# A change to a kernel

A Trainium2 kernel in Tile. Each change is traced through the code before it is run; then its result is given, and at the end why.

## The inputs

From the reference program:

~~~python
D_MODEL = 1024
BATCH = 1
SEQ = 512
DEPTH = 1
CTX_LEN = 256
GRID_W = 64
MIX_WIDTH = D_MODEL
FOURIER_WIDTH = MIX_WIDTH // 2
LRU_WIDTH = MIX_WIDTH // 2
FOURIER_HEADS = 8
FOURIER_HEAD_DIM = FOURIER_WIDTH // FOURIER_HEADS
LRU_HEADS = 8
LRU_HEAD_DIM = LRU_WIDTH // LRU_HEADS
IN_WIDTH = FOURIER_WIDTH + 2 * LRU_WIDTH
CONV_W = 4
LRU_C = 8.0
PEER_HEADS = 8
PEER_NKEYS = 128
PEER_EXPERTS = PEER_NKEYS * PEER_NKEYS
PEER_KEY_HALF = 128
PEER_TOPK = 16
PEER_CHUNK = 128
N_MOD = 6
EPS = 1e-6
kernel_name = 'hybrid_fnet_rglru_peer_block'
_drawn_inputs = setup_inputs
def setup_inputs(seed: int = 0) -> dict:
    key = jax.random.key(seed)
    ks = jax.random.split(key, 24)
    D = D_MODEL
    def nrm(k, shape, scale):
        return jax.random.normal(k, shape, jnp.float32) * scale
    u = jax.random.uniform(ks[14], (DEPTH, 2, LRU_WIDTH), jnp.float32, minval=0.9, maxval=0.999)
    a0 = u ** (1.0 / LRU_C)
    return {
        'x': nrm(ks[0], (BATCH, SEQ, D), 1.0),
        'c': nrm(ks[1], (BATCH, D), 1.0),
        'ctx': nrm(ks[2], (BATCH, CTX_LEN, D), 1.0),
        'c_ctx': nrm(ks[3], (D,), 1.0),
        'w_mod': nrm(ks[4], (DEPTH, D, N_MOD * D), 0.5 * D ** -0.5),
        'b_mod': nrm(ks[5], (DEPTH, N_MOD * D), 0.02),
        'norm1_g': 1.0 + nrm(ks[6], (DEPTH, D), 0.02),
        'w_in': nrm(ks[7], (DEPTH, D, IN_WIDTH), D ** -0.5),
        'conv_w': nrm(ks[8], (DEPTH, CONV_W, LRU_WIDTH), CONV_W ** -0.5),
        'conv_b': nrm(ks[9], (DEPTH, LRU_WIDTH), 0.02),
        'lru_w_a': nrm(ks[10], (DEPTH, 2, LRU_HEADS, LRU_HEAD_DIM, LRU_HEAD_DIM), LRU_HEAD_DIM ** -0.5),
        'lru_b_a': nrm(ks[11], (DEPTH, 2, LRU_WIDTH), 0.02),
        'lru_w_x': nrm(ks[12], (DEPTH, 2, LRU_HEADS, LRU_HEAD_DIM, LRU_HEAD_DIM), LRU_HEAD_DIM ** -0.5),
        'lru_b_x': nrm(ks[13], (DEPTH, 2, LRU_WIDTH), 0.02),
        'lru_lambda': jnp.log(a0) - jnp.log1p(-a0),
        'fourier_out_g': 1.0 + nrm(ks[15], (DEPTH, FOURIER_WIDTH), 0.02),
        'lru_out_g': 1.0 + nrm(ks[16], (DEPTH, LRU_WIDTH), 0.02),
        'w_out': nrm(ks[17], (DEPTH, MIX_WIDTH, D), MIX_WIDTH ** -0.5),
        'norm2_g': 1.0 + nrm(ks[18], (DEPTH, D), 0.02),
        'peer_w_q': nrm(ks[19], (DEPTH, D, PEER_HEADS * 2 * PEER_KEY_HALF), D ** -0.5),
        'peer_sub_keys': nrm(ks[20], (DEPTH, PEER_HEADS, 2, PEER_NKEYS, PEER_KEY_HALF), PEER_KEY_HALF ** -0.5),
        'peer_u': nrm(ks[21], (DEPTH, PEER_EXPERTS, D), D ** -0.5),
        'peer_v': nrm(ks[22], (DEPTH, PEER_EXPERTS, D), PEER_HEADS ** -0.5),
        'final_norm_g': 1.0 + nrm(ks[23], (D,), 0.02),
    }
def setup_inputs(seed=0):
    import zlib
    import numpy as np
    out = dict(_drawn_inputs(seed))
    spreads = {}
    factors = {'ctx': 3.404,
     'norm1_g': 7.05,
     'conv_b': 7.899,
     'lru_b_a': 27.992,
     'lru_b_x': 24.215,
     'fourier_out_g': 22.073,
     'lru_out_g': 53.708,
     'norm2_g': 28.134,
     'final_norm_g': 25.378}
    for name, (base, spread) in spreads.items():
        noise = np.random.default_rng([zlib.crc32(name.encode()), seed]).standard_normal(out[name].shape)
        drawn = base * np.exp(spread * noise) if base else spread * noise
        out[name] = __import__('jax').numpy.asarray(drawn.astype(out[name].dtype))
    for name, factor in factors.items():
        out[name] = (out[name] * factor).astype(out[name].dtype)
    return out
~~~

## The kernel

This version passes the check below. Parts that the changes do not touch are left out, as marked.

~~~python
import itertools
from contextlib import ExitStack
import numpy as np
import concourse.bass as bass
import concourse.tile as tile
from concourse import mybir
F32 = mybir.dt.float32
F32R = mybir.dt.float32r
F16 = mybir.dt.float16
U32 = mybir.dt.uint32
I32 = mybir.dt.int32
AF = mybir.ActivationFunctionType
ALU = mybir.AluOpType
P = 128
T = 512
C = 256
L = C + T
ND = 8
NB = 4
EPS = 1e-6
GSC = 8192.0
ROWLEN = [16, 8, 5, 4, 3, 2, 2, 2] + [1] * 8
START = [sum(ROWLEN[:r]) for r in range(16)]
NCAND = 50
TC = 16
TG = 160
TB = TG - P
QB = P // TB
TD = T - TG
NCH = TD // TC
NSP = 5
JG = 8
NG = P // JG
V_BMOD, V_N1, V_N2, V_FN, V_CW, V_CB, V_BA, V_BX, V_LAM, V_FG, V_LG, V_SEL, V_SEL2 = (
    0, 48, 56, 64, 72, 88, 92, 100, 108, 116, 120, 124, 132)
NV = 136
NBUF = 35
NACT = 20
NW = 8
RA, RV, RS = 15, 13, 11
PASSING = (2, 5)
KEPT = (2, 5, 7)
def build(tc, xT, ctxT, c2t, vecs, wm, wu, wf, wg, wgate, wo, wq, keys, u, v, urow, vrow,
# ... lines 44 to 46 left out
    V, S, G, PE = nc.vector, nc.scalar, nc.gpsimd, nc.tensor
    es = ExitStack()
    cpool = es.enter_context(tc.tile_pool(name="const", bufs=1))
    xpool = es.enter_context(tc.tile_pool(name="xres", bufs=1))
    raws = es.enter_context(tc.tile_pool(name="raw", bufs=2))
    wspl = es.enter_context(tc.tile_pool(name="wsplit", bufs=2))
    psum = es.enter_context(tc.tile_pool(name="psum", bufs=1, space=bass.MemoryType.PSUM))
    dpool = es.enter_context(tc.tile_pool(name="dram", bufs=1, space=bass.MemoryType.DRAM))
    def act(o, i, f, bias=None, scale=None, **kw):
        if bias is not None:
            kw["bias"] = bias
        if scale is not None:
            kw["scale"] = scale
        return S.activation(o, i, f, **kw)
    def after(ins, prev, why):
        if prev is not None:
            tc.add_manual_dep(ins, prev.name,
                              mybir.DependencyInfo(mybir.DependencyClass.NoSync,
                                                   mybir.DependencyReason.DATA), reason=why)
    last = [None]
    def traced():
        return nc.cur_bb.bb.instructions
    def in_order(first, engines):
        ins = traced()
        k = next(n for n in reversed(range(len(ins))) if ins[n] is first)
        prev = {}
        for i in list(ins[k:]):
            if i.engine in engines:
                after(i, prev.get(i.engine), "program order")
                prev[i.engine] = i
        return ins[-1], prev
    def hold_back(mark, engines):
        at, prev = mark
        ins = traced()
        k = next(n for n in reversed(range(len(ins))) if ins[n] is at)
        for i in list(ins[k + 1:]):
            if i.engine in engines and i.engine in prev:
                after(i, prev[i.engine], "program order")
    def tact(*a, **kw):
        ins = act(*a, **kw).ins
        after(ins, last[0], "activation table order")
        last[0] = ins
    def pst(tag="ps", n=512, dt=F32):
        return psum.tile([P, n], dt, tag=tag, name="ps_" + tag, bufs={"ps": 5, "pm": 1, "pa": 2}[tag])
    def load(ap, st="", cuts=1):
        t = raws.tile([P, 2048], F32, tag="raw" + st, name="raw")
        n = 2048 // cuts
        for c in range(cuts):
            nc.sync.dma_start(t[:, c * n:(c + 1) * n], ap[:, c * n:(c + 1) * n])
        return t
    lo_ins = [None]
    lo_by = [G]
    def split(dst, src, lo_eng=None):
        act(dst[0], src, AF.Copy)
        lo_ins[0] = (lo_eng or V).tensor_tensor(dst[1], src, dst[0].bitcast(F32), op=ALU.subtract).ins
        return dst
    def split_w(raw, h, lo_eng=None, st=""):
        return split((wspl.tile([P, 1024], F32R, tag="whi" + st, name="whi"),
                      wspl.tile([P, 1024], F32R, tag="wlo" + st, name="wlo")),
                     raw[:, h * 1024:(h + 1) * 1024], lo_eng)
    def mm3(ps, a, b, start, stop):
        PE.matmul(ps, a[0], b[0], start=start, stop=False)
        PE.matmul(ps, a[0], b[1], start=False, stop=False)
        PE.matmul(ps, a[1], b[0], start=False, stop=stop)
    def cut(pair, sl):
        return pair[0][:, sl], pair[1][:, sl]
    vec = cpool.tile([P, NV], F32, name="vec")
    first_load = nc.sync.dma_start(vec, vecs).ins
    ones = cpool.tile([P, P], F32, name="ones")
    V.memset(ones, 1.0)
    epst = cpool.tile([P, 1], F32, name="epst")
    V.memset(epst, EPS)
    mods = cpool.tile([P, 48], F32, name="mods")
    modc = cpool.tile([P, 16], F32, name="modc")
    def rsqrt(r, m, ss, n):
        tact(r, ss, AF.Abs_reciprocal_sqrt, bias=epst, scale=1.0 / n)
        V.tensor_scalar(m, ss, 1.0 / n, EPS, op0=ALU.mult, op1=ALU.add)
        V.scalar_tensor_tensor(m, m, -0.5, r, op0=ALU.mult, op1=ALU.mult)
        V.tensor_tensor(m, m, r, op=ALU.mult)
        V.scalar_tensor_tensor(r, m, 1.5, r, op0=ALU.add, op1=ALU.mult)
    px = ExitStack()
    xspool = px.enter_context(tc.tile_pool(name="xsp", bufs=1, side="right"))
    x2 = [(xpool if d in KEPT else xspool).tile([P, T], F32, name=f"x{d}") for d in range(ND)]
    rstd2 = xspool.tile([P, T], F32, name="rstd2")
    p1 = ExitStack()
    bp = p1.enter_context(tc.tile_pool(name="b", bufs=NBUF))
    p1c = p1.enter_context(tc.tile_pool(name="p1c", bufs=1))
    def bt(dt=F32, n=L):
        return bp.tile([P, n], dt, tag="b", name="b")
    def bt2(n):
        return bt(F32R, n), bt(F32R, n)
    cc = cpool.tile([P, ND, 2], F32, name="cc")
    nc.sync.dma_start(cc, c2t)
    gel2 = p1c.tile([P, 1024], F32, name="gel2")
    cc32 = cpool.tile([P, ND, 32], F32, name="cc32")
    V.memset(cc32, 0.0)
    xn = [bt() for d in range(ND)]
    rawm = {}
    def mod_load(n, st=""):
        rawm[n] = load(wm[n // 8, n % 8], st)
    for d in range(ND):
        nc.sync.dma_start(x2[d], xT[d])
    for n in range(4):
        mod_load(n, ("", "U")[n % 2])
    for d in range(ND):
        nc.sync.dma_start(xn[d][:, :C], ctxT[d])
    rawu = {0: load(wu[0], cuts=2)}
    for n in range(4, 8):
        mod_load(n, ("U", "")[n % 2])
    rawu[1] = load(wu[1], "U")
    graw = load(wgate)
    in_order(first_load, (nc.sync.engine,))
    start = traced()[-1]
    lam = vec[:, V_LAM:V_LAM + 8]
    sp, e_, s_, q_, z8, n8 = (cpool.tile([P, 8], F32, name=n) for n in ("sp", "e_", "s_", "q_", "z8", "n8"))
    tact(e_, lam, AF.Abs)
    tact(e_, e_, AF.Exp, scale=-1.0)
    sg = cpool.tile([P, ND, 2], F32, name="sg")
    tact(sg, cc, AF.Sigmoid)
    V.tensor_tensor(cc32[:, :, 0:2], cc, sg, op=ALU.mult)
    modp = {}
    def mod_mm(n):
        t = rawm.pop(n)
        if n < 8:
            m, first, final = -1 - n // 4, n % 4 == 0, n % 4 == 3
            ds = [2 * (n % 4) + j // 2 for j in range(4)]
        else:
            m, first, final = n // 8, n % 8 == 0, n % 8 == 7
            ds = [n % 8] * 4
        if first:
            modp[m] = pst("pm")
        for j in range(4):
            PE.matmul(modp[m][32 * j:32 * j + 32], cc32[:, ds[j]], t[:, j * 512:(j + 1) * 512],
                      start=first, stop=final)
    def mod_first(z):
        sb = bt(F32, 512)
        act(sb, modp[-1 - z], AF.Copy)
        pT = pst("pa", 32)
        for b in range(4):
            PE.matmul(pT[:, 4 * b:4 * b + 4], sb[:, b * P:(b + 1) * P], vec[:, V_SEL2:V_SEL2 + 4], start=True, stop=True)
        pv = pT[:, :16].rearrange("p (b j z) -> p z j b", b=4, j=2)
        o = 8 - 8 * z
        for k, mm in enumerate((mods, modc)):
            V.tensor_tensor(mm[:, o:o + 8].rearrange("p (j b) -> p j b", j=2), pv[:, k],
                            vec[:, V_BMOD + o:V_BMOD + o + 8].rearrange("p (j b) -> p j b", j=2), op=ALU.add)
    def mod_out(m):
        sb = bt(F32, 512)
        act(sb, modp[m], AF.Copy)
        pT = pst("pa", 32)
        for b in range(4):
            PE.matmul(pT[:, 8 * b:8 * b + 8], sb[:, b * P:(b + 1) * P], vec[:, V_SEL:V_SEL + 8], start=True, stop=True)
        pv = pT.rearrange("p (b j z) -> p z j b", b=4, j=4)
        sl = slice(16 * m, 16 * m + 16)
        V.tensor_tensor(mods[:, sl].rearrange("p (j b) -> p j b", j=4), pv[:, 0],
                        vec[:, V_BMOD + 16 * m:V_BMOD + 16 * m + 16].rearrange("p (j b) -> p j b", j=4), op=ALU.add)
    hx = []
    rstd = bt()
    m = bt()
    def mean_squares(src, n, ss, ds):
        for d in ds:
            sq = bt()
            act(sq[:, :n], src[d], AF.Square)
            if n == T:
                if d % 2 == 0:
                    even = sq
                    continue
                V.tensor_tensor(sq[:, :n], sq[:, :n], even[:, :n], op=ALU.add)
            PE.matmul(ss[:, :n], ones, sq[:, :n], start=(d < 2 if n == T else d == 0), stop=(d == ND - 1))
    sx, sc = slice(C, L), slice(0, C)
    ssx, ssc = pst(), pst()[:, :C]
    mean_squares(x2, T, ssx, range(ND))
    rsqrt(rstd[:, sx], m[:, sx], ssx, 1024)
    V.tensor_scalar(s_, e_, 2.0, None, op0=ALU.add)
    V.reciprocal(s_, s_)
    V.tensor_tensor(s_, s_, e_, op=ALU.mult)
    V.tensor_tensor(q_, s_, s_, op=ALU.mult)
    V.memset(sp, 1.0 / 17)
    for n in (15, 13, 11, 9, 7, 5, 3, 1):
        V.tensor_tensor(sp, sp, q_, op=ALU.mult)
        V.tensor_scalar(sp, sp, 1.0 / n, None, op0=ALU.add)
    V.tensor_tensor(sp, sp, s_, op=ALU.mult)
    V.tensor_scalar(e_, lam, -1.0, 0.0, op0=ALU.mult, op1=ALU.max)
    V.scalar_tensor_tensor(sp, sp, 2.0, e_, op0=ALU.mult, op1=ALU.add)
    V.tensor_scalar(z8, sp, 8.0, None, op0=ALU.mult)
    V.tensor_scalar(n8, sp, -8.0, None, op0=ALU.mult)
    for n in range(4):
        mod_mm(n)
    mod_first(0)
    A1 = cpool.tile([P, 2, ND], F32, name="A1")
    for z, mm in enumerate((mods, modc)):
        V.scalar_tensor_tensor(A1[:, z], mm[:, 8:16], 1.0, vec[:, V_N1:V_N1 + 8], op0=ALU.add, op1=ALU.mult)
    def hx_norm(d, z, src, sl):
        V.scalar_tensor_tensor(xn[d][:, sl], src, A1[:, z, d:d + 1], rstd[:, sl], op0=ALU.mult, op1=ALU.mult)
# ... lines 240 to 243 left out
    for d in range(ND):
        hx_norm(d, 1, xn[d][:, sc], sc)
    mod_mm(4)
    mod_mm(5)
    wpu = [split_w(rawu[0], h) for h in range(2)]
    mod_mm(6)
    mod_mm(7)
    mod_first(1)
    parts = ((sc, modc), (sx, mods))
    def hx_high(d):
        hx.append(bt2(L))
        for sl, mm in parts:
            act(hx[d][0][:, sl], xn[d][:, sl], AF.Identity, bias=mm[:, d:d + 1])
    def hx_low(d):
        for sl, mm in parts:
            V.scalar_tensor_tensor(hx[d][1][:, sl], xn[d][:, sl], mm[:, d:d + 1], hx[d][0][:, sl].bitcast(F32),
                                   op0=ALU.add, op1=ALU.subtract)
    pss0 = [(pst(), pst()) for h in range(2)]
    def u_mm(pss, wps, d):
        for h in range(2):
            a = cut(wps[h], slice(d * P, (d + 1) * P))
            mm3(pss[h][0][:, :C], a, cut(hx[d], slice(0, C)), d == 0, d == ND - 1)
            mm3(pss[h][1], a, cut(hx[d], slice(C, L)), d == 0, d == ND - 1)
# ... lines 267 to 270 left out
    wpu1 = [split_w(rawu[1], h, V, "U") for h in range(2)]
    opened = in_order(start, (PE.engine, S.engine, V.engine))
    pads = []
    for n in range(2):
        pad = p1c.tile([P, 259 + 8 * 67], F32, name=f"pad{n}")
        G.memset(pad, 0.0)
        pads.append(pad)
    def u_evac(k, psc, psx):
        pad = pads[k % 2]
        act(pad[:, 2:258], psc[:, :C], AF.Copy)
        act(pad[:, 259:].rearrange("p (r w) -> p r w", r=8)[:, :, 2:66],
            psx.rearrange("p (r w) -> p r w", r=8), AF.Copy)
    def conv(k):
        pad = pads[k % 2]
        pc = pad[:, :259]
        px = pad[:, 259:].rearrange("p (r w) -> p r w", r=8)
        y = bt()
        yc = y[:, :C]
        yx = y[:, C:].rearrange("p (r w) -> p r w", r=8)
# ... lines 290 to 301 left out
    def y_split(k):
        split(ys[k][1], ys[k][0])
# ... lines 304 to 307 left out
    def gates(k):
        w, h = k // 2, k % 2
        y, yp = ys[k]
        for dr in range(2):
            gt = []
            for g in range(2):
                o = ((dr * 2 + g) * 2 + h) * P
                a = cut(gp[w], slice(o, o + P))
                psc = pst()
                psx = pst()
                mm3(psc[:, :C], a, cut(yp, slice(0, C)), True, True)
                mm3(psx, a, cut(yp, slice(C, L)), True, True)
                r = bt()
                o = (V_BA if g == 0 else V_BX) + 4 * dr + k
                tact(r[:, :C], psc[:, :C], AF.Sigmoid, bias=vec[:, o:o + 1])
                tact(r[:, C:], psx, AF.Sigmoid, bias=vec[:, o:o + 1])
                gt.append(r)
            G.tensor_tensor(gt[1], gt[1], y, op=ALU.mult)
            rr[k, dr], xx[k, dr] = gt
    aa = {}
    def decays(ks):
        for k in ks:
            for dr in range(2):
                o = 4 * dr + k
                r = rr[k, dr]
                a = aa[k, dr] = bt()
                tact(a, r, AF.Exp, scale=n8[:, o:o + 1])
                tact(r, r, AF.Tanh, scale=z8[:, o:o + 1])
                a2 = bt()
                G.tensor_tensor(a2, a, a, op=ALU.mult)
                V.scalar_tensor_tensor(r, a2, 1.0, r, op0=ALU.add, op1=ALU.mult)
    def scans(ks):
        for k in ks:
            for dr in range(2):
                r, xi, a = rr[k, dr], xx[k, dr], aa[k, dr]
                tact(r, r, AF.Sqrt)
                V.tensor_tensor(xi, xi, r, op=ALU.mult)
                if dr == 0:
                    V.tensor_tensor_scan(r, a, xi, 0.0, op0=ALU.mult, op1=ALU.add)
                    hsum.append(r)
                else:
                    V.tensor_tensor_scan(r[:, C - 1::-1], a[:, C - 1::-1], xi[:, C - 1::-1], 0.0,
                                         op0=ALU.mult, op1=ALU.add)
                    V.tensor_tensor_scan(r[:, L - 1:C - 1:-1], a[:, L - 1:C - 1:-1], xi[:, L - 1:C - 1:-1],
                                         r[:, 0:1], op0=ALU.mult, op1=ALU.add)
                    V.tensor_tensor(hsum[-1][:, C:], hsum[-1][:, C:], r[:, C:], op=ALU.add)
    c64_sb = p1c.tile([P, 2, 2, P], F32R, name="c64_sb")
# ... lines 355 to 358 left out
    def gate_weights(k):
        w, h = k // 2, k % 2
        if h == 0:
            rawg[0] = load(wg[w], "U")
        wpg[k] = split_w(rawg[0], h, V, "U")
    def gate_branch(k):
        ps = pst("pa")
        for d in range(ND):
            mm3(ps, cut(wpg[k], slice(d * P, (d + 1) * P)), cut(hx[d], slice(C, L)), d == 0, d == ND - 1)
        t = gel2[:, k * 512:(k + 1) * 512] if k < 2 else bt(F32, 512)
        act(t, ps, AF.Copy)
        gel.append(t)
    def u_block(k):
        pss = (pst(), pst())
        for d in range(ND):
            a = cut(wpu1[k % 2], slice(d * P, (d + 1) * P))
            mm3(pss[0][:, :C], a, cut(hx[d], slice(0, C)), d == 0, d == ND - 1)
            mm3(pss[1], a, cut(hx[d], slice(C, L)), d == 0, d == ND - 1)
        u_evac(k, *pss)
    def mod_cols(w, st=""):
        mod_load(8 + w, st)
        if w:
            mod_mm(7 + w)
        if w == 8:
            mod_out(1)
    start = traced()[-1]
    u_evac(0, *pss0[0])
# ... lines 386 to 406 left out
    decays([0, 1])
    gate_branch(1)
    gate_weights(3)
    scans([0, 1])
    mod_cols(2)
    gate_branch(2)
    gates(2)
    gates(3)
    mod_cols(3)
    fps = [pst() for _ in range(4)]
    rawf = [load(wf[w]) for w in range(2)]
    def f_weights(k):
        return split_w(rawf[k // 2], k % 2)
    def f_mm(k, wp):
        for e in range(2):
            d = 2 * k + e
            b = cut(wp, slice(e * 512, (e + 1) * 512))
            for t4 in range(4):
                mm3(fps[t4], cut(hx[d], slice(C + t4 * P, C + (t4 + 1) * P)), b, d == 0, d == ND - 1)
# ... lines 426 to 436 left out
    f1 = f_weights(3)
    scans([2])
    f_mm(2, f0)
    f_mm(3, f1)
    raw = load(dft, "U")
    dsb = [split_w(raw, s, V, "U") for s in range(2)]
    rawo = [load(wo[w]) for w in range(2)]
    def out_weights(k):
        wp = split_w(rawo[k // 2], k % 2, V, ("", "U")[k // 2 % 2])
        if k % 2 and k < 4:
            rawo.append(load(wo[2 + k // 2]))
        return wp
    fs = [split(bt2(512), fps[t4]) for t4 in range(4)]
    scans([3])
    Ys = []
    def dft_seq(k):
        ps = pst()
        for s in range(2):
            for t4 in range(4):
                a = cut(fs[t4], slice(k * P, (k + 1) * P))
                mm3(ps[:, s * 256:(s + 1) * 256], a, cut(dsb[s], slice(t4 * 256, (t4 + 1) * 256)), t4 == 0, t4 == 3)
        return split(bt2(512), ps)
    def dft_head(k, ab):
# ... lines 460 to 465 left out
        Y = bt(F32, 512)
# ... lines 467 to 472 left out
    def scaled_split(src, col):
        hi, lo = bt2(512)
        act(hi, src, AF.Copy, scale=col)
        V.scalar_tensor_tensor(lo, src, col, hi.bitcast(F32), op0=ALU.mult, op1=ALU.subtract)
        return hi, lo
    def dft_out(k, Y):
        Ys.append(scaled_split(Y, vec[:, V_FG + k:V_FG + k + 1]))
    def dft_sum(k, Y):
        act(Y, Y, AF.Square)
        if k:
            G.tensor_tensor(Y0, Y0, Y, op=ALU.add)
    def rec_out(k):
        rx = hsum[k][:, C:]
        V.tensor_tensor(rx, rx, gel[k], op=ALU.mult)
        if "rx" in dbg:
            nc.sync.dma_start(dbg["rx"][k], rx)
        sq = sqr if k == 0 else bt(F32, 512)
        act(sq, rx, AF.Square)
        if k:
            G.tensor_tensor(sqr, sqr, sq, op=ALU.add)
# ... lines 493 to 519 left out
    def rec_norm(k):
        rx = hsum[k][:, C:]
        G.tensor_tensor(rx, rx, r, op=ALU.mult)
        mr.append(scaled_split(rx, vec[:, V_LG + k:V_LG + k + 1]))
    def out_mm(k, wp, ms):
        pss = []
        for e in range(2):
            ps = pst("ps")
            for c in range(NB):
                o = (e * 4 + c) * P
                mm3(ps, cut(wp, slice(o, o + P)), ms[c], c == 0, c == NB - 1)
            pss.append(ps)
        return pss
    def out_add(k, pss, r=None):
        for e in range(2):
            d = 2 * (k % 4) + e
            if r is None:
                V.scalar_tensor_tensor(x2[d], pss[e], mods[:, 16 + d:17 + d], x2[d], op0=ALU.mult, op1=ALU.add)
            else:
                t = bt(F32, 512)
                V.scalar_tensor_tensor(t, pss[e], mods[:, 16 + d:17 + d], r, op0=ALU.mult, op1=ALU.mult)
                G.tensor_tensor(x2[d], x2[d], t, op=ALU.add)
    sq2 = bt(F32, 512)
    ss2 = []
    def x2_sums(k):
        if k == 3:
            ss2.append(pst("pa"))
        for e in range(2):
            d = 2 * k + e
            sq = bt(F32, 512) if d else sq2
            act(sq, x2[d], AF.Square)
            if d == ND - 1:
                PE.matmul(ss2[0], ones, sq, start=False, stop=True)
            elif d == ND - 2:
                PE.matmul(ss2[0], ones, sq2, start=True, stop=False)
                PE.matmul(ss2[0], ones, sq, start=False, stop=False)
            elif d:
                G.tensor_tensor(sq2, sq2, sq, op=ALU.add)
    psk = {}
    for k in range(8):
        psk[k] = out_mm(k, wpo[k], Ys if k < 4 else mr)
        if k == 1:
            ssf, ssr = pst("pa"), pst("pa")
            PE.matmul(ssf, ones, Y0, start=True, stop=True)
            PE.matmul(ssr, ones, sqr, start=True, stop=True)
            rF = bt(F32, 512)
            rsqrt(rF, bt(F32, 512), ssf, 512)
            r = bt(F32, 512)
            rsqrt(r, bt(F32, 512), ssr, 512)
            out_add(0, psk[0], rF)
        if k:
# ... lines 571 to 575 left out
        if 0 < k < 3:
            rec_norm(2 * k - 2)
            rec_norm(2 * k - 1)
        if k < 7:
            mod_cols(9 + k, "U")
        if k == 5:
            raw0 = load(wq[0])
        if k == 7:
            mod_mm(23)
            mod_out(2)
        if k == 6:
            wpq = [split_w(raw0, p, V) for p in range(2)]
    x2_sums(3)
    rsqrt(rstd2, bt(F32, 512), ss2[0], 1024)
    in_order(start, (PE.engine, S.engine, V.engine))
    if "x2" in dbg:
        for d in range(ND):
            nc.sync.dma_start(dbg["x2"][d], x2[d])
    hold_back(opened, (S.engine, V.engine, PE.engine))
    p1.close()
    if "stop1" in dbg:
        for d in range(ND):
            nc.sync.dma_start(out[d], x2[d])
        es.close()
        return
    hp = es.enter_context(tc.tile_pool(name="h2", bufs=1))
    ap_ = es.enter_context(tc.tile_pool(name="acts", bufs=3))
    pt0 = ExitStack()
    tp = pt0.enter_context(tc.tile_pool(name="tmp", bufs=4))
    A2 = hp.tile([P, ND], F32, name="A2")
    V.tensor_scalar(A2, mods[:, 32:40], 1.0, None, op0=ALU.add)
    V.tensor_tensor(A2, A2, vec[:, V_N2:V_N2 + 8], op=ALU.mult)
    eyeR = hp.tile([P, P], F32R, name="eyeR")
    G.dma_start(eyeR, eye)
    def tmp():
        return tp.tile([P, T], F32, tag="sq", name="sq")
    h2 = []
    for d in range(ND):
        xn = tmp()
        hi, lo = hp.tile([P, T], F32R, name=f"h2h{d}"), hp.tile([P, T], F32R, name=f"h2l{d}")
        shift = mods[:, 24 + d:25 + d]
        V.scalar_tensor_tensor(xn, x2[d], A2[:, d:d + 1], rstd2, op0=ALU.mult, op1=ALU.mult)
        act(hi, xn, AF.Identity, bias=shift)
        V.scalar_tensor_tensor(lo, xn, shift, hi.bitcast(F32), op0=ALU.add, op1=ALU.subtract)
        h2.append((hi, lo))
    pt0.close()
    X2d = dpool.tile([ND, P, T], F32, name="X2d")
    for d in range(ND):
        if d not in KEPT:
            nc.sync.dma_start(X2d[d], x2[d])
    px.close()
    gx = tc.tile_pool(name="gx", bufs=1)
    gxp = es.enter_context(gx)
    eidx = gxp.tile([P, P], I32, name="eidx")
    gw = gxp.tile([P, P], F32, name="gw")
    dots = gxp.tile([P, P], F32, name="dots")
    eidxB = gxp.tile([P, P // QB], I32, name="eidxB")
    gwB = gxp.tile([P, P // QB], F32, name="gwB")
    dotsB = gxp.tile([P, P // QB], F32, name="dotsB")
    pt = ExitStack()
    tpool = pt.enter_context(tc.tile_pool(name="tok", bufs=1))
    pq = ExitStack()
    qp = pq.enter_context(tc.tile_pool(name="q", bufs=2))
    def transposed(n):
        return tpool.tile([P, T], F16, name=n)
    posT, i1T, i2T, ghT, glT = (transposed(n) for n in ("posT", "i1T", "i2T", "ghT", "glT"))
    M = qp.tile([P, 4, 2, 8, 16], F32, name="M", bufs=1)
    I = qp.tile([P, 4, 2, 8, 16], U32, name="I", bufs=1)
    SC = qp.tile([P, 4, 8, 16], F32, name="SC", bufs=1)
    PO = qp.tile([P, 4, 8, 16], U32, name="PO", bufs=1)
    def top16(src, n, vals, idx):
        V.max(vals[:, 0:8], src)
        V.max_index(idx[:, 0:8], vals[:, 0:8], src)
        rest = qp.tile([P, n], F32, tag=f"rest{n}", name="rest")
        V.match_replace(rest, vals[:, 0:8], src, -3.4e38)
        V.max(vals[:, 8:16], rest)
        V.max_index(idx[:, 8:16], vals[:, 8:16], rest)
    def scores(h, p, kp, qT):
        sc = qp.tile([P, T], F32, tag="sc", name="sc")
        for b in range(2):
            ps = pst().rearrange("p (t c) -> p t c", t=2)
            for t in range(2):
                a = cut(qT, slice((2 * b + t) * P, (2 * b + t + 1) * P))
                PE.matmul(ps[:, t], a[0], kp[:, p].rearrange("p c k -> p (c k)"), start=True, stop=False)
                PE.matmul(ps[:, t, :P], a[1], kp[:, p, 0], start=False, stop=True)
            sc2 = qp.tile([P, 2, 256], F32, tag="sc2", name="sc2")
            act(sc2, ps, AF.Copy)
            G.tensor_tensor(sc[:, b * 256:(b + 1) * 256].rearrange("p (t k) -> p t k", t=2),
                            sc2[:, :, :P], sc2[:, :, P:], op=ALU.add)
        for t4 in range(4):
            top16(sc[:, t4 * P:(t4 + 1) * P], P, M[:, t4, p, h], I[:, t4, p, h])
        if p == 0:
            return
        cand = qp.tile([P, 4, NCAND], F32, tag="cand", name="cand")
        s1 = M[:, :, 0, h]
        s2 = M[:, :, 1, h]
        for a in range(8):
            n = ROWLEN[a]
            V.tensor_tensor(cand[:, :, START[a]:START[a] + n], s2[:, :, 0:n],
                            s1[:, :, a:a + 1].to_broadcast([P, 4, n]), op=ALU.add)
        V.tensor_tensor(cand[:, :, 42:50], s1[:, :, 8:16], s2[:, :, 0:1].to_broadcast([P, 4, 8]), op=ALU.add)
        for t4 in range(4):
            top16(cand[:, t4], NCAND, SC[:, t4, h], PO[:, t4, h])
    def turn(n):
        return ("", "U")[n % 2]
    def act_tile():
        return ap_.tile([P, JG // 2, TD], F32, tag="act", name="act")
    def steps_a(g, lo_eng, done):
        for w in range(JG // 2):
            raw = load(u[g * (JG // 2) + w], "U" if lo_eng else turn(w))
            for h in range(2):
                wp = split_w(raw, h, lo_by[0] if lo_eng else None, "U" if lo_eng else turn(h))
# ... lines 688 to 691 left out
                if w % 2 == 0 and h == 0:
                    at = act_tile()
                act(at[:, (2 * w + h) % 4], ps[:, :TD], AF.Gelu_apprx_tanh)
                if w % 2 and h:
                    done(g, w // 2, at)
                yield
    Ad = dpool.tile([NSP, 2, P, JG // 2 * TD], F32, name="Ad")
    def spill(g, z, at):
        nc.sync.dma_start(Ad[g, z], at.rearrange("p j t -> p (j t)"))
    spilled = itertools.chain.from_iterable(steps_a(g, G, spill) for g in range(NSP))
    late = None
    for h in range(8):
        raw = load(wq[h]) if h else None
        kraw = qp.tile([P, 256], F32, tag="kraw", name="kraw")
        nc.sync.dma_start(kraw, keys[h])
        kp = qp.tile([P, 2, 2, P], F32R, tag="kp", name="kp")
        split((kp[:, :, 0], kp[:, :, 1]), kraw.rearrange("p (s k) -> p s k", s=2), G)
        for p in range(2):
# ... lines 710 to 713 left out
            qT = split((qp.tile([P, T], F32R, tag="qhi", name="qhi"),
                        qp.tile([P, T], F32R, tag="qlo", name="qlo")), ps)
            if late:
                scores(*late)
            if p:
                next(spilled)
            late = (h, p, kp, qT)
    scores(*late)
    next(spilled)
    next(spilled)
    SCv = SC.rearrange("p a h k -> p (a h) k")
    EX = qp.tile([P, 32, 16], F32, name="EX", bufs=1)
    Z = qp.tile([P, 32], F32, name="Z", bufs=1)
    V.tensor_tensor(EX, SCv, SCv[:, :, 0:1].to_broadcast([P, 32, 16]), op=ALU.subtract)
    act(EX, EX, AF.Exp)
    V.tensor_reduce(Z, EX, axis=mybir.AxisListType.X, op=ALU.add)
    V.reciprocal(Z, Z)
    V.scalar_tensor_tensor(EX, EX, GSC, Z[:, :, None].to_broadcast([P, 32, 16]), op0=ALU.mult, op1=ALU.mult)
    GH = qp.tile([P, 4, P], F16, name="GH", bufs=1)
    GL = qp.tile([P, 4, P], F16, name="GL", bufs=1)
    EXv = EX.rearrange("p (a h) k -> p a (h k)", a=4)
    V.tensor_copy(GH, EXv)
    V.tensor_tensor(GL, EXv, GH, op=ALU.subtract)
    V.tensor_copy(gw, EXv[:, 0])
    NS = P // QB
    for q in range(QB):
        nc.sync.dma_start(gwB[q * TB:(q + 1) * TB], EXv[0:TB, 1, q * NS:(q + 1) * NS])
    IH = qp.tile([P, 4, 2, P], F16, name="IH", bufs=1)
    V.tensor_copy(IH, I.rearrange("p a s h k -> p a s (h k)"))
    PH = qp.tile([P, 4, P], F16, name="PH", bufs=1)
    V.tensor_copy(PH, PO.rearrange("p a h k -> p a (h k)"))
    selt = qp.tile([P, 33, P], F16, name="selt", bufs=1)
    nc.sync.dma_start(selt, sel)
    ident = selt[:, 32]
    r1T = qp.tile([P, T], F16, name="r1T", bufs=1)
    r2T = qp.tile([P, T], F16, name="r2T", bufs=1)
    for dst, src in ((posT, lambda a: PH[:, a]), (r1T, lambda a: IH[:, a, 0]), (r2T, lambda a: IH[:, a, 1]),
                     (ghT, lambda a: GH[:, a]), (glT, lambda a: GL[:, a])):
        ps = pst()
        for a in range(4):
            PE.matmul(ps[:, a * P:(a + 1) * P], src(a), ident, start=True, stop=True)
        act(dst, ps, AF.Copy)
    def gather_idx(dst, rT, base, terms, cond, op):
        acc = pst("pm")
        n = len(terms)
        todo = []
        def add(k, t):
            PE.matmul(acc, ident, t, start=(k == 0), stop=(k == n - 1))
        for k, (c, thr) in enumerate(terms):
            if c is None:
                PE.matmul(acc, selt[:, base + k], rT, start=(k == 0), stop=(k == n - 1))
                continue
            ps = pst()
            PE.matmul(ps, selt[:, base + k], rT, start=True, stop=True)
            t = qp.tile([P, T], F16, tag="lk", name="lk", bufs=3)
            V.scalar_tensor_tensor(t, cond, float(thr), ps, op0=op, op1=ALU.mult)
# ... lines 770 to 772 left out
            if k % 4 == 3:
                next(spilled)
        for z in todo:
            add(*z)
        act(dst, acc, AF.Copy)
    gather_idx(i1T, r1T, 0, [(None, 0)] + [(1, START[a]) for a in range(1, 16)], posT, ALU.is_ge)
    bT = qp.tile([P, T], F16, name="bT", bufs=1)
    V.tensor_scalar(bT, posT, 40.0, None, op0=ALU.subtract)
    V.scalar_tensor_tensor(bT, posT, 42.0, bT, op0=ALU.is_ge, op1=ALU.mult)
    V.tensor_tensor(bT, posT, bT, op=ALU.subtract)
    for a in range(1, 8):
        m = qp.tile([P, T], F16, tag="bm", name="bm", bufs=1)
        V.tensor_scalar(m, posT, float(START[a]), float(ROWLEN[a - 1]), op0=ALU.is_ge, op1=ALU.mult)
        V.tensor_tensor(bT, bT, m, op=ALU.subtract)
    gather_idx(i2T, r2T, 16, [(1, b) for b in range(16)], bT, ALU.is_equal)
    for b, n, e in ((0, P, eidx), (1, TB, qp.tile([TB, P], I32, name="eB", bufs=1))):
        ps = pst()
# ... lines 790 to 792 left out
        e2 = qp.tile([P, P], F32, tag="e2", name="e2", bufs=2)
# ... lines 794 to 799 left out
    op_ = po.enter_context(tc.tile_pool(name="oh", bufs=2))
    lo_by[0] = V
    iof = raws.tile([P, P, 2], F32, tag="raw", name="iof")
    G.iota(iof, pattern=[[1, P], [0, 2]], base=0, channel_multiplier=0, allow_small_or_imprecise_dtypes=True)
    io = op_.tile([P, P, 2], F16, name="io", bufs=1)
    V.tensor_copy(io, iof)
    Gd = dpool.tile([NG, P, NCH, JG * TC], F32, name="Gd")
    PR = [P, TC // 2, P, 2]
    iob = io[:, None].to_broadcast(PR)
    for ch in range(NCH):
        sl = slice(TG + ch * TC, TG + (ch + 1) * TC)
        def row(t):
            return t[:, sl].rearrange("p (q r) -> p q r", r=2)[:, :, None, :].to_broadcast(PR)
        X0 = op_.tile(PR, F16, tag="X0", name="X0")
        Y0 = op_.tile(PR, F16, tag="Y0", name="Y0", bufs=1)
        Y1 = op_.tile(PR, F16, tag="Y1", name="Y1")
        Y2 = op_.tile(PR, F16, tag="Y2", name="Y2")
        V.tensor_tensor(X0, iob, row(i1T), op=ALU.is_equal)
        V.tensor_tensor(Y0, iob, row(i2T), op=ALU.is_equal)
        V.tensor_tensor(Y1, Y0, row(ghT), op=ALU.mult)
        V.tensor_tensor(Y2, Y0, row(glT), op=ALU.mult)
        stg = op_.tile([P, P, TC], F32, tag="stg", name="stg")
# ... lines 822 to 835 left out
    wpool = es.enter_context(tc.tile_pool(name="wts", bufs=NW // 2))
    gpool = es.enter_context(tc.tile_pool(name="gts", bufs=2))
    rp = es.enter_context(tc.tile_pool(name="rows", bufs=6))
    class Weights:
        def __init__(self, g, at=None):
            self.gt = gpool.tile([P, NCH, JG, TC], F32, tag="gt", name="gt")
            nc.sync.dma_start(self.gt, Gd[g].rearrange("p c (j t) -> p c j t", j=JG))
            if at is None:
                at = [act_tile() for z in range(2)]
                for z in range(2):
                    nc.sync.dma_start(at[z].rearrange("p j t -> p (j t)"), Ad[g, z])
            self.at = at
            self.n = 0
            self.ws = []
        def mul(self):
            if self.n < JG:
                j = self.n
                if j % 2 == 0:
                    a = self.at[j // 4][:, j % 4:j % 4 + 2].rearrange("p j (c t) -> p j c t", t=TC)
                    V.tensor_tensor(a, a, self.gt[:, :, j:j + 2].rearrange("p c j t -> p j c t"), op=ALU.mult)
                self.n += 1
        def make(self):
            j = len(self.ws)
            if j < JG:
                if self.n == j:
                    self.mul()
                if j % 2 == 0:
                    self.pair = split((wpool.tile([P, 2, TD], F32R, tag="wh", name="wh"),
                                       wpool.tile([P, 2, TD], F32R, tag="wl", name="wl")),
                                      self.at[j // 4][:, j % 4:j % 4 + 2])
                self.ws.append((self.pair[0][:, j % 2], self.pair[1][:, j % 2]))
    res = {}
    def phase_v(g, cur, nxt=None):
        first, final = g == order[0], g == order[-1]
# ... lines 870 to 898 left out
    foldR = rp.tile([P, TB], F32R, name="foldR", bufs=1)
    for q in range(QB):
        G.dma_start(foldR[q * TB:(q + 1) * TB], eye[0:TB, 0:TB])
    def token_rows(name, pick):
        r = rp.tile([P, 1024], F32, name=name, bufs=1)
        for z in range(2):
            ps = pst()
            for k in range(4):
                o = ps[:, k * P:(k + 1) * P]
                for c, t in enumerate(pick(4 * z + k)):
                    PE.matmul(o, t, eyeR, start=(c == 0), stop=(c == 1))
            act(r[:, z * 512:(z + 1) * 512], ps, AF.Copy)
        return r
    def repeated(d):
        t = rp.tile([P, 1024], F32R, tag="row", name="row")
        for c in range(2):
            act(t[:, c * P:(c + 1) * P].rearrange("p (q t) -> p q t", q=QB),
                h2[d][c][:, None, P:TG].to_broadcast([P, QB, TB]), AF.Copy)
            yield t[:, c * P:(c + 1) * P]
    def make_rows():
        B.append(token_rows("hrowB", repeated))
        A.append(token_rows("hrow", lambda d: [h[:, 0:P] for h in h2[d]]))
    oacc = rp.tile([P, 1024], F32, name="oacc", bufs=1)
    oaccB = rp.tile([P, 1024], F32, name="oaccB", bufs=1)
    A = [eidx, dots, gw, oacc]
    B = [eidxB, dotsB, gwB, oaccB]
    pace = [None]
    def fetch(tab, e, s):
        t = rp.tile([P, 1024], F32, tag="row", name="row")
        G.indirect_dma_start(out=t, out_offset=None, in_=tab,
                             in_offset=bass.IndirectOffsetOnAxis(ap=e[:, s:s + 1], axis=0))
        return t
    def row_u(X, s):
        e, dt, _, _, hr = X
        t = fetch(urow, e, s)
        ins = V.scalar_tensor_tensor(t, t, 1.0, hr, op0=ALU.mult, op1=ALU.mult, accum_out=dt[:, s:s + 1])
        after(ins.ins, pace[0], "rows spread over the groups")
    def row_w(X, sl):
        dv, gv = X[1][:, sl], X[2][:, sl]
        act(dv, dv, AF.Gelu_apprx_tanh)
        V.scalar_tensor_tensor(gv, gv, 1.0 / GSC, dv, op0=ALU.mult, op1=ALU.mult)
    def row_v(X, s):
        e, _, g, o = X[:4]
        t = fetch(vrow, e, s)
        if s == 0:
            ins = V.tensor_scalar(o, t, g[:, s:s + 1], None, op0=ALU.mult)
        else:
            ins = V.scalar_tensor_tensor(o, t, g[:, s:s + 1], o, op0=ALU.mult, op1=ALU.add)
        after(ins.ins, pace[0], "rows spread over the groups")
# ... lines 948 to 955 left out
    def tmp2():
        return rp.tile([P, 1024], F32, tag="row", name="row")
    def sum_squares(acc, d, sl, n):
        sq = tmp2()[:, :n] if d else acc[:, :n]
        act(sq, x2[d][:, sl], AF.Square)
        if 0 < d < ND - 1:
            G.tensor_tensor(acc[:, :n], acc[:, :n], sq, op=ALU.add)
        return sq
    def finish(acc, sq, sl, n):
        ss = pst("pa")
        PE.matmul(ss[:, :n], ones, acc[:, :n], start=True, stop=False)
# ... lines 967 to 979 left out
    def rows_done():
        for o, r, sl in ((oaccB, foldR, slice(P, TG)), (oacc, eyeR, slice(0, P))):
            hl = split([rp.tile([P, 1024], F32R, tag="row", name="row") for _ in range(2)], o)
            for d in range(ND):
                ps = pst("pa")
                for c in range(2):
                    PE.matmul(ps[:, sl], hl[c][:, d * P:(d + 1) * P], r, start=(c == 0), stop=(c == 1))
                xd = x2[d][:, sl]
                V.scalar_tensor_tensor(xd, ps[:, sl], mods[:, 40 + d:41 + d], xd, op0=ALU.mult, op1=ALU.add)
        for d in range(ND):
            sq = sum_squares(A[4], d, slice(0, TG), TG)
        finish(A[4], sq, slice(0, TG), TG)
# ... lines 992 to 999 left out
    def some_rows():
        k = step[0]
        step[0] += 1
        pace[0] = lo_ins[0]
        for f, *a in jobs[place[k]:place[k + 1]]:
            f(*a)
        if k == len(share) - 1:
            rows_done()
    def phase_a(g, cur=None, once=None):
        at = []
        for _ in steps_a(g, None, lambda g, z, t: at.append(t)):
            if once:
                once()
                once = None
            if cur:
                cur.make()
            some_rows()
        return at
    cur = Weights(NSP, phase_a(NSP, None, make_rows))
    for g in order:
        if NSP <= g < NG - 1:
            nxt = Weights(g + 1, phase_a(g + 1, cur))
        else:
            nxt = Weights((g + 1) % NG) if g != order[-1] else None
            if g == order[-2]:
                xr = gpool.tile([P, NCH, JG, TC], F32, tag="gt", name="gt").rearrange("p c j t -> p (c j t)")
                for k, d in enumerate(d for d in range(ND) if d not in KEPT):
                    x2[d] = xr[:, k * T:(k + 1) * T]
                    nc.sync.dma_start(x2[d], X2d[d])
        sq = phase_v(g, cur, nxt)
        cur = nxt
    finish(oacc, sq, slice(TG, T), TD)
    es.close()
def r12(a):
    a = np.ascontiguousarray(a, dtype=np.float32)
    b = a.view(np.uint32).astype(np.uint64)
    b = (b + 0x7FF + ((b >> 12) & 1)) & 0xFFFFF000
    return b.astype(np.uint32).view(np.float32)
def hilo(c):
    hi = r12(c.astype(np.float32))
    return hi, r12((c - hi.astype(np.float64)).astype(np.float32))
def prep(i):
    a = {}
    a["xT"] = i["x"][0].T.reshape(ND, P, T)
    a["ctxT"] = i["ctx"][0].T.reshape(ND, P, C)
    cols = lambda z: z.reshape(-1, P).T
    a["vecs"] = np.concatenate([cols(z) for z in (
        i["b_mod"][0], i["norm1_g"][0], i["norm2_g"][0], i["final_norm_g"], i["conv_w"][0],
        i["conv_b"][0], i["lru_b_a"][0], i["lru_b_x"][0], i["lru_lambda"][0],
        i["fourier_out_g"][0], i["lru_out_g"][0])]
                               + [np.eye(P, dtype=np.float32).reshape(P, 4, 32)[:, :, :2].reshape(P, 8)]
                               + [np.eye(P, dtype=np.float32).reshape(P, 2, 2, 32)[..., :2].sum(1).reshape(P, 4)], 1)
    a["c2t"] = np.stack([i["c"][0], i["c_ctx"]]).reshape(2, ND, P).transpose(2, 1, 0)
    wm = np.array(i["w_mod"][0].reshape(ND, P, 3, 2048).transpose(2, 0, 1, 3))
    wm[0] = (i["w_mod"][0][:, :2048].reshape(4, 2, P, 2, 1024)[:, :, :, ::-1]
             .transpose(3, 0, 2, 1, 4).reshape(ND, P, 2048))
    a["wm"] = wm
    w = i["w_in"][0]
    st = lambda m: m.reshape(ND, P, 2, 2, P).transpose(2, 1, 3, 0, 4).reshape(2, P, 2048)
    a["wf"] = w[:, :512].reshape(2, 4, P, 512).transpose(0, 2, 1, 3).reshape(2, P, 2048)
    a["wu"] = st(w[:, 512:1024])
    a["wg"] = st(w[:, 1024:])
    gt = np.zeros((P, 2, 2, 2, 2, P), np.float32)
    for g, n in enumerate(("lru_w_a", "lru_w_x")):
        z = i[n][0].reshape(2, 2, 2, 2, 64, 64)
        for s in range(2):
            gt[64 * s:64 * s + 64, :, :, g, :, 64 * s:64 * s + 64] = z[:, :, :, s].transpose(3, 1, 0, 2, 4)
    a["wgate"] = gt.reshape(P, 2048)
    a["wo"] = (i["w_out"][0].reshape(2, 4, P, 2, 4, P).transpose(0, 3, 2, 4, 1, 5)
               .reshape(4, P, 2048))
    a["wq"] = i["peer_w_q"][0].reshape(ND, P, 8, 2, P).transpose(2, 1, 3, 0, 4).reshape(8, P, 2048)
    a["keys"] = i["peer_sub_keys"][0].transpose(0, 3, 1, 2).reshape(8, P, 256)
    a["u"] = i["peer_u"][0].reshape(P, 64, 2, ND, P).transpose(1, 4, 2, 3, 0).reshape(64, P, 2048)
    a["v"] = (i["peer_v"][0].reshape(P, NG, JG, 4, 2, P).transpose(1, 3, 0, 4, 2, 5)
              .reshape(NG * 4, P, 2048))
    a["urow"] = i["peer_u"][0]
    a["vrow"] = i["peer_v"][0]
# ... lines 1077 to 1080 left out
    z[1, :, 0] = 1.0 - 2.0 * (np.arange(T) % 2)
    a["dft"] = z.reshape(2, 4, P, 256).transpose(2, 0, 1, 3).reshape(P, 2048)
    m = np.arange(64)
    ang = 2 * np.pi * ((m[:, None] * m[None]) % 64) / 64
# ... lines 1085 to 1093 left out
def consts_sel():
    s = np.zeros((16, P, P), np.float32)
    for a in range(16):
        for h in range(8):
            s[a, h * 16 + a, h * 16:h * 16 + 16] = 1
    z = np.concatenate([s[:1], s[1:] - s[:-1], s, np.eye(P, dtype=np.float32)[None]])
    return z.transpose(1, 0, 2).astype(np.float16)
NAMES = ["xT", "ctxT", "c2t", "vecs", "wm", "wu", "wf", "wg", "wgate", "wo", "wq", "keys",
         "u", "v", "urow", "vrow", "dft", "c64", "sel", "eye"]
def kernel(**inputs):
# ... lines 1104 to 1109 left out
    args = [nc.dram_tensor(n, arr[n].shape, _mybir.dt.from_np(arr[n].dtype), kind="ExternalInput").ap()
            for n in NAMES]
    o = nc.dram_tensor("out", (ND, P, T), F32, kind="ExternalOutput").ap()
# ... lines 1113 to 1117 left out
~~~

## The check

Each version is built for the chip and then run in the instruction-level simulator with its race detector on. The run must end, and the outputs must be finite and agree with the reference within bounds. A version can fail by a data race, a semaphore race, a deadlock, NaN or inf, wrong values, a read of memory that it has not written, or a refusal by the build. The simulator fills memory that was never written with NaN and refuses most reads of bytes that still belong to an earlier tile. Tile gives a tile its slot at its first write; tiles of one tag take their slots in the order in which the code first writes them, while other ready work may be reordered; a deadlock over slots is found when the kernel is built. The race detector takes semaphore waits and drains, with what follows from them, as order. Queue order serves between TensorE's matmuls and transposes, except in the row-tile case below; on another engine it does not order a compute instruction's write after an earlier compute instruction's read, whatever the distance. It also counts as data races, when nothing orders them, two engines on one PSUM bank and 32-partition quadrant, reads included; two matmuls from different row tiles of one tiling mode into one bank and quadrant; and two Pool instructions in which different Q7 cores both read or both write the same 16 partitions, the cores being counted from each operand's start partition. A wait on an engine's compute instruction covers its earlier compute instructions. Most reads of SBUF or PSUM bytes last written under another tensor's name are refused, padding included.

## Change 1, to the kernel above

~~~diff
--- before.py
+++ after.py
@@ -407,10 +407,10 @@
     decays([0, 1])
     gate_branch(1)
     gate_weights(3)
-    scans([0, 1])
     mod_cols(2)
     gate_branch(2)
     gates(2)
+    scans([0, 1])
     gates(3)
     mod_cols(3)
     fps = [pst() for _ in range(4)]
@@ -715,12 +715,11 @@
                         qp.tile([P, T], F32R, tag="qlo", name="qlo")), ps)
             if late:
                 scores(*late)
-            if p:
+            if p or h == 0:
                 next(spilled)
             late = (h, p, kp, qT)
+    next(spilled)
     scores(*late)
-    next(spilled)
-    next(spilled)
     SCv = SC.rearrange("p a h k -> p (a h) k")
     EX = qp.tile([P, 32, 16], F32, name="EX", bufs=1)
     Z = qp.tile([P, 32], F32, name="Z", bufs=1)
~~~

### Trace

1. The diff, hunk by hunk.
 - Hunk 1 moves `scans([0, 1])` from before `mod_cols(2)` to between `gates(2)` and `gates(3)`. It touches tag "b" (35 slots of [P, 768] F32), `rr`, `xx`, `aa`, `hsum`, the order of `tact` calls, and the `in_order` chain on S.
 - Hunk 2 changes where `next(spilled)` is called: `if p or h == 0`, then one call before `scores(*late)` instead of two after it. It touches tags "raw", "whi", "wlo", "act", "pa" and the DRAM tile `Ad`.

2. Count of spill steps. Before: p==1 for h=0..7 gives 8, plus 2, making 10. After: h=0 gives 2, h=1..7 gives 7, plus 1, making 10. `gather_idx` takes `next(spilled)` at k % 4 == 3, so 4 each over 16 terms, 8 in two calls; a left-out line may hold more. `steps_a` yields once per h in `w % 2 and h` or per w: the printed indentation puts `yield` at the level of `for h`'s body or of the `if`, and lines 688 to 691 are left out. The total is unchanged either way, so every spilled group is complete exactly as before when the next stage begins.

3. First trip of hunk 2. At h=0, p=0: `raw = load(wq[h]) if h else None`, so wpq comes from the earlier `raw0`, made with `split_w(raw0, p, V)` under tags "whi"/"wlo", bufs 2. Is wpq[1] still needed when the new `next(spilled)` allocates? `steps_a` with lo_eng=G uses `load(..., "U")` and `split_w(..., "U")`, that is tags "rawU", "whiU", "wloU". wpq holds the untagged slots, so the new early call cannot displace wpq[1]. The tags differ, and this point closes.

4. Other users of the U slots at that time: `wpo` and `mod_cols(9 + k, "U")` belong to the earlier phase and are all read before; `mod_mm(23)` takes the last rawm. The spilled generator's act tile comes from `ap_`, bufs 3, written by S and read by `nc.sync.dma_start(Ad[g, z], ...)`; same sequence. PSUM: each step takes "pa" tiles in short life, and `qT` was already split out of its ps. `late` is None at h=0,p=0, so only the step runs. Nothing holds "pa" across it.

5. Last trip: `next(spilled)` before `scores(*late)`. late holds kp and qT in qp, bufs 2, untouched by a step. `h2` is the other input and is complete. M and SC are still written by `scores` before SCv is read. Closed.

6. Hunk 1, data. Do `gates(2)` and `mod_cols(2)` depend on the scans? `gates(k)` reads `ys[k]`, `gp` and writes rr[2], xx[2]. `scans([0, 1])` reads rr, xx, aa for k=0,1, all set by gates(0/1) in left-out lines and `decays([0, 1])`. hsum is appended in order 0, 1, then `scans([2])`, `scans([3])`, so `hsum[k]` keeps its index. `V.tensor_tensor_scan(r, a, xi, ...)` is the same code. Values are unchanged.

7. Hunk 1, activation order. `tact` chains NoSync edges in trace order: gates(2) Sigmoids, then Sqrt for scans, then gates(3) Sigmoids. Only table switches are added. `in_order` follows the same trace order on PE, S and V, so no edge opposes the trace.

8. Hunk 1, slots. What is live at `gates(2)` now? hx is 16 tiles. ys[k] holds y and a bt2 pair, 3 each: ys[2], ys[3] 6 tiles if built already; lines 386 to 406 are left out. For k=0,1: rr 4, xx 4, aa 4, making 12. gel for k=2 is `bt(F32, 512)`, 1 tile, written by `gate_branch(2)`. Sum so far 16+6+12+1 = 35. Then gates(2) first-writes 4 more: gt for dr 0,1.

9. Question: can gates(2) get its r tiles? Before the move, scans freed xi and a (8) and the reverse r (2), leaving 2: 16+6+2+1 = 25, and gates(2) and gates(3) add 8 to reach 33, minus released ys pairs. After the move, the first r of gates(2) needs a 36th slot while rr, xx, aa of k=0,1 await `scans([0, 1])`, whose Sqrt instructions are ordered later on S through the `in_order` chain.

10. Does anything shrink the 35? `rstd` and `m`, xn tiles and a2 are dead. gp takes slots if built by bt2; its allocation is in left-out lines. ys[2] and ys[3] may be made later than assumed, but gates(2) and gates(3) follow with no printed conv or `y_split` between, so y and the split pair of both exist before `decays([0, 1])` unless those are in the left-out part's later end, which still precedes it. y_split's pair `ys[k][1]` is written in `split`, and gates(3) reads it with no y_split printed after line 406. So 6 stands.

11. With 35 held, the first `tact(r[:, :C], ...)` of gates(2) waits for a release. The releases come from the Sqrt and scan instructions, first written after it in trace order and held behind it by `after(ins, last[0], ...)`. That tact waits for a slot the later ones free: a cycle, found at build.

12. Weighing: hunk 2 closes by its distinct tags. Hunk 1 keeps values but extends 10 tiles' lives over four new tiles and a gel tile, against NBUF = 35. The left-out lines could lower the count, though the printed ones reach the limit. Forecast: a slot deadlock at build.

Verdict before the run: it deadlocks (chance of passing: 22 in 100).

### Result

The version deadlocked.

~~~text
DeadlockException: Deadlock detected!
Tile raw_1006 (needed by I-1007, InstDMACopy from kernel.py::95) is waiting for a slot of tag 'raw' (without tag= or offset=, a tile's tag is its name) of pool 'raw' (bufs=2); all of that tag's slots are held by raw_855, raw_996.
Tile b_896 (needed by I-897, InstActivation from kernel.py::60) is waiting for a slot of tag 'b' (without tag= or offset=, a tile's tag is its name) of pool 'b' (bufs=35); all of that tag's slots are held by b_332, b_333, b_350, b_351, b_368, b_369, b_386, b_387, b_404, b_405, b_422, b_423, b_440, b_441, b_458, b_459, b_588, b_599, b_611, b_622, b_628, b_637, b_638, b_705, b_716, b_728, b_739, b_745, b_754, b_755, b_801, b_807, b_813, b_819, b_886.
Tile ps_ps_912 (needed by I-916, InstMatmult from kernel.py::108) is waiting for a slot of tag 'ps' of pool 'psum' (bufs=5); all of that tag's slots are held by ps_ps_888, ps_ps_889, ps_ps_899, ps_ps_900, ps_ps_911.
Tile raw_1133 (needed by I-1134, InstDMACopy from kernel.py::95) is waiting for a slot of tag 'rawU' of pool 'raw' (bufs=2); all of that tag's slots are held by raw_1018, raw_1024.
If the tiles on a line above must be live at the same time, raise bufs= for their tag or give some of them another tag.
  line 1112, in kernel: with _tile.TileContext(nc) as tc:
~~~

## Trying a fix

Step 11 found it: `b_896` is the first `r` of `gates(2)`, and its message line lists 35 holders, `b_886` fitting step 8's `gel` tile. Ten wait on `scans([0, 1])`. The repair must run those scans before `gates(2)` allocates; raising `NBUF` would spend unverified space.

~~~diff
--- before.py
+++ after.py
@@ -410,6 +410,6 @@
     mod_cols(2)
     gate_branch(2)
+    scans([0, 1])
     gates(2)
-    scans([0, 1])
     gates(3)
     mod_cols(3)
~~~

`scans` takes no tile, so it can run with all 35 slots held, the `gel` tile included, and then frees ten. `gates(2)` and `gates(3)` add eight to 25, reaching 33. The scans still follow `mod_cols(2)` and `gate_branch(2)`, so the delay is kept in part. The peak of 35 leaves no spare slot, but the message shows it being reached. The other risk is a fault in the second hunk, whose ten steps and separate tags look sound. Chance of passing: 91 in 100.

The patched version passed the check.

The run confirms that placing `scans([0, 1])` before `gates(2)` cures the deadlock and that 35 slots carry the peak; the patched version was not run on a chip. The scans stay behind `mod_cols(2)` and `gate_branch(2)`, while the placement behind `gates(2)` is given up. The second hunk passed only as part of the whole. The "must" before the run is stricter than the count: `scans([0])` alone frees five, which leaves 30, and the four tiles of `gates(2)` then make 34, so `scans([1])` could by the count stay behind `gates(2)`; that was not run.

## Why change 1 failed

The rule that decides is Tile's: a tile takes its slot at its first write and keeps it until its last use, and a wait for a slot that only later-ordered work can free is refused at build. Here the code's own `tact` and `in_order` edges fix that order. Before the change, `scans([0, 1])` stood ahead of both `gate_branch(2)` and `gates(2)`, so its tiles could be released first.

On a chip. The build stops while the instructions are being ordered, so no program exists and nothing reaches a chip.

The trace in hindsight. The forecast was right, and steps 8, 9 and 11 decided it: the sum of 35 held, and step 9's 25 and 33 recount correctly. Step 1 is false where it gives "raw", "whi" and "wlo" as the tags of the moved steps: with `lo_eng` set to `G` they use "rawU", "whiU" and "wloU", as step 3 says. Step 2 is false where it leaves the yield open as "once per h in `w % 2 and h` or per w": the printed `yield` stands in the `for h` body, so each group yields 8 times. Its count of 10 `next(spilled)` calls before and after holds. Step 4's claim that each step takes `pa` tiles "in short life", and step 8's "6 tiles if built already", rested on left-out lines; the held list supports the 6. No line of the message shows a fault in the moved `next(spilled)` calls, and the patched version passed with them in place, which agrees with steps 3 to 5.

To carry over. When a block that frees tiles is moved past one that allocates from the same tag, add up the live tiles at each new first write against `bufs`, and check whether order edges or dependences keep the freeing work behind that write.
